# A change to a kernel

A Trainium2 kernel in Tile. Each change is traced through the code before it is run; then its result is given, and at the end why.

## The inputs

From the reference program:

~~~python
D_MODEL = 1024
BATCH = 1
SEQ = 1024
DEPTH = 1
HEAD_DIM = 64
ATTN_GROUPS = ((128, 1), (512, 4), (2048, 16))
ATTN_HEADS_PER_GROUP = 4
ATTN_HEADS = ATTN_HEADS_PER_GROUP * len(ATTN_GROUPS)
ATTN_WIDTH = ATTN_HEADS * HEAD_DIM
BAND_BLOCK = 128
RET_HEADS = 6
RET_QK_DIM = 64
RET_V_DIM = 128
RET_QK_WIDTH = RET_HEADS * RET_QK_DIM
RET_V_WIDTH = RET_HEADS * RET_V_DIM
RET_CHUNK = 128
MEM_LEN = 256
MEM_HEADS = 4
MEM_HEAD_DIM = 128
MEM_WIDTH = MEM_HEADS * MEM_HEAD_DIM
N_BRANCHES = 3
IN_WIDTH = 3 * ATTN_WIDTH + 2 * RET_QK_WIDTH + 2 * RET_V_WIDTH + MEM_WIDTH
D_FF = 2816
CONV_WIDTH = 3
ROPE_THETA = 10000.0
EPS = 1e-6
NEG_INF = -1e30
kernel_name = 'hybrid_dilated_retention_memory_encoder'
_first_inputs = setup_inputs
_narrow_inputs = setup_inputs
~~~

The reference program's inputs, by name, type and shape:

~~~text
x: float32 [1, 1024, 1024]
mem: float32 [1, 256, 1024]
g_mix: float32 [1, 1024]
w_in: float32 [1, 1024, 5120]
w_mem_kv: float32 [1, 1024, 1024]
g_mem: float32 [1, 1024]
ret_decay_fwd: float32 [1, 6]
ret_decay_bwd: float32 [1, 6]
g_ret: float32 [1, 768]
w_proj_attn: float32 [1, 768, 1024]
w_proj_ret: float32 [1, 768, 1024]
w_proj_mem: float32 [1, 512, 1024]
w_gate: float32 [1, 1024, 3072]
b_gate: float32 [1, 3072]
w_out: float32 [1, 1024, 1024]
g_ffn: float32 [1, 1024]
w_up: float32 [1, 1024, 5632]
conv_w: float32 [1, 3, 5632]
conv_b: float32 [1, 5632]
w_down: float32 [1, 2816, 1024]
g_final: float32 [1024]
~~~

## The kernel

This version passes the check below.

~~~python
from contextlib import ExitStack
import numpy as np
import concourse.bass as bass
import concourse.tile as tile
from concourse import mybir
from concourse.masks import make_identity
from concourse._compat import with_exitstack
F32 = mybir.dt.float32
F32R = mybir.dt.float32r
AF = mybir.ActivationFunctionType
ALU = mybir.AluOpType
AX = mybir.AxisListType
P = 128
D = 1024
S = 1024
KT = D // P
NT = S // P
MEM = 256
DFF = 2816
NEG = -1e30
EPS = 1e-6
AH_W = 768
OFF_QA, OFF_KA, OFF_VA = 0, 768, 1536
OFF_QR, OFF_KR, OFF_VR, OFF_GR, OFF_QM = 2304, 2688, 3072, 3840, 4608
HALF = 512
PAIRS = [(g, s) for s in range(2) for g in range(3)]
def shape_tables():
    f32 = np.float32
    inv = f32(10000.0) ** (-(np.arange(0, 64, 2, dtype=f32) / f32(64)))
    ang = np.arange(S, dtype=f32)[:, None] * inv[None, :].astype(f32)
    cos, sin = np.cos(ang).T.astype(f32), np.sin(ang).T.astype(f32)
    cosT = np.tile(cos, (4, 1))
    sinT = np.concatenate([-sin, sin, -sin, sin], 0)
    i = np.arange(P)[:, None]
    j = np.arange(2 * P)[None, :]
    m = np.zeros((P, 7, P), f32)
    m[:, 0:2] = np.where(np.abs(i + 64 - j) <= 64, 0, NEG).reshape(P, 2, P)
    m[:, 2:4] = np.where(np.abs(i - j) <= 64, 0, NEG).reshape(P, 2, P)
    m[:, 4:6] = np.where(np.abs(i + 128 - j) <= 64, 0, NEG).reshape(P, 2, P)
    m[:, 6] = np.where(i // 64 == j[:, :P] // 64, 0, NEG)
    r = np.zeros((P, 4, P), f32)
    c = np.arange(P)
    r[:, 0] = np.maximum(c[None, :] - c[:, None], 0)
    r[:, 1] = np.maximum(c[:, None] - c[None, :], 0)
    r[:, 2] = (c + 1)[None, :]
    r[:, 3] = (P - c)[None, :]
    z = np.zeros((P, 12), f32)
    z[:, :6] = (P - 1 - c)[:, None]
    z[:, 6:] = c[:, None]
    return {
        "t_rope": np.ascontiguousarray(np.stack([cosT, sinT], 1).astype(f32)),
        "t_mask": m,
        "t_ret": r,
        "t_zeta": z,
    }
def merge(a, b):
    out, i, j = [], 0, 0
    while i < len(a) or j < len(b):
        if j >= len(b) or (i < len(a) and i * len(b) <= j * len(a)):
            out.append(a[i])
            i += 1
        else:
            out.append(b[j])
            j += 1
    return out
def run(steps):
    for s in steps:
        s()
def tile_chunks(w, blocks):
    return np.stack([
        w[r0:r0 + nr, c0:c0 + n].reshape(nr // P, P, n).transpose(1, 0, 2).reshape(P, -1)
        for r0, nr, c0, n in blocks
    ])
def mixer_blocks():
    r = []
    for j in range(3):
        r += [("i", 0, D, OFF_QR + P * j, P), ("i", 0, D, OFF_KR + P * j, P),
              ("i", 0, 512, OFF_VR + 256 * j, 256), ("i", 512, 512, OFF_VR + 256 * j, 256),
              ("i", 0, D, OFF_GR + 256 * j, P), ("i", 0, D, OFF_GR + 256 * j + P, P)]
    for g, s in PAIRS:
        r += [("i", 0, D, o + 256 * g + P * s, P) for o in (OFF_QA, OFF_KA, OFF_VA)]
    r += [("i", 0, D, OFF_QM + P * h, P) for h in range(2)]
    r += [("m", 0, D, P * h, P) for h in range(4)]
    r += [("m", 256 * q, 256, 512, 512) for q in range(4)]
    r += [("i", 0, D, OFF_QM + P * h, P) for h in range(2, 4)]
    return r
def mlp_blocks():
    r = []
    for g in range(DFF // 256 + 1):
        if g < DFF // 256:
            for b in (2 * g, 2 * g + 1):
                r += [("u", 0, D, b * P, P), ("u", 0, D, DFF + b * P, P)]
        if g > 0:
            r += [("d", 256 * (g - 1), 256, 0, 512), ("d", 256 * (g - 1), 256, 512, 512)]
    return r
def col_blocks(w, c0, n):
    return tile_chunks(w, [(0, w.shape[0], c0 + P * i, P) for i in range(n)])
def lay_out(i):
    w_in, kv, up, down = (i[n][0] for n in ("w_in", "w_mem_kv", "w_up", "w_down"))
    pick = {"i": w_in, "m": kv, "u": up, "d": down}
    cols = lambda v: np.asarray(v).reshape(-1, P).T
    f, b = i["ret_decay_fwd"][0], i["ret_decay_bwd"][0]
    top = np.arange(P)[:, None] < 64
    vec = [cols(i["g_mix"]), cols(i["g_mem"]), cols(i["g_ret"]), cols(i["b_gate"]), cols(i["g_ffn"]),
           cols(i["conv_w"][0, 0]), cols(i["conv_w"][0, 1]), cols(i["conv_w"][0, 2]), cols(i["conv_b"]),
           np.broadcast_to(f, (P, 6)), np.broadcast_to(b, (P, 6)), np.where(top, f, b)]
    r = {
        "x": i["x"][0], "mem": i["mem"][0],
        "vec": np.concatenate(vec, 1),
        "w_mix": np.concatenate([tile_chunks(pick[t], [blk]) for t, *blk in mixer_blocks()]),
        "w_gate": col_blocks(i["w_gate"][0], 0, 24),
        "w_pa": col_blocks(i["w_proj_attn"][0], 0, 8),
        "w_pr": col_blocks(i["w_proj_ret"][0], 0, 8),
        "w_pm": col_blocks(i["w_proj_mem"][0], 0, 8),
        "w_out": tile_chunks(i["w_out"][0], [(r0, 512, 256 * c, 256) for c in range(4) for r0 in (0, 512)]),
        "w_mlp": np.concatenate([tile_chunks(pick[t], [blk]) for t, *blk in mlp_blocks()]),
        "g_final": i["g_final"],
    }
    r.update(shape_tables())
    return {n: np.ascontiguousarray(v) for n, v in r.items()}
@with_exitstack
def encoder_block(ctx: ExitStack, tc: tile.TileContext, x, mem, vec, w_mix, w_gate, w_pa, w_pr, w_pm,
                  w_out, w_mlp, g_final, t_rope, t_mask, t_ret, t_zeta, out):
    nc = tc.nc
    PS = bass.MemoryType.PSUM
    out = out[0]
    def pool(name, **kw):
        kw.setdefault("bufs", 1)
        return tc.tile_pool(name=name, reuse_waits="tile", **kw)
    cst = ctx.enter_context(tc.tile_pool(name="cst", bufs=1))
    dram = ctx.enter_context(tc.tile_pool(name="dram", bufs=1, space=bass.MemoryType.DRAM))
    ident = cst.tile([P, P], F32, name="ident")
    make_identity(nc, ident)
    vt = cst.tile([P, 248], F32, name="vec")
    gmix, gmem, gret, bgate, gffn = vt[:, 0:8], vt[:, 8:16], vt[:, 16:22], vt[:, 22:46], vt[:, 46:54]
    cw = [vt[:, 54 + 44 * i:98 + 44 * i] for i in range(3)]
    cb = vt[:, 186:230]
    nhalf = cst.tile([P, 16], F32, name="nhalf")
    nc.gpsimd.memset(nhalf, -0.5)
    yr_d = dram.tile([768, S], F32, name="yr_d")
    ya_d = dram.tile([768, S], F32, name="ya_d")
    def mm3(o, lh, ll, rh, rl, first, last, skip=False):
        kw = dict(skip_group_check=True) if skip else {}
        nc.tensor.matmul(o, lh, rh, start=first, stop=False, **kw)
        nc.tensor.matmul(o, lh, rl, start=False, stop=False, **kw)
        nc.tensor.matmul(o, ll, rh, start=False, stop=last, **kw)
    def hilo(hi, lo, src):
        nc.scalar.copy(hi, src)
        nc.vector.tensor_sub(lo, src, hi.bitcast(F32))
    class WStream:
        def __init__(self, wp, specs, ahead=2, raw_bufs=3, bufs=3):
            self.wp, self.specs, self.raw_bufs, self.bufs = wp, specs, raw_bufs, bufs
            self.raw, self.done = [], []
            self.i, self.ahead = 0, ahead
        def _load(self):
            src, a, b = self.specs[len(self.raw)]
            t = self.wp.tile([P, a, b], F32, name="wraw", tag="wraw", bufs=self.raw_bufs)
            nc.sync.dma_start(t, src)
            self.raw.append(t)
        def _prep(self):
            i = len(self.done)
            while len(self.raw) <= i:
                self._load()
            _, a, b = self.specs[i]
            h = self.wp.tile([P, a, b], F32R, name="wh", tag="wh", bufs=self.bufs)
            l = self.wp.tile([P, a, b], F32R, name="wl", tag="wl", bufs=self.bufs)
            hilo(h, l, self.raw[i])
            self.raw[i] = None
            self.done.append((h, l))
        def preload(self, n):
            while len(self.raw) < n:
                self._load()
        def get(self):
            i = self.i
            self.i += 1
            while len(self.raw) < min(i + 1 + self.ahead, len(self.specs)):
                self._load()
            while len(self.done) < min(i + 2, len(self.specs)):
                self._prep()
            r = self.done[i]
            self.done[i] = None
            return r
    def chunk_spec(w, i, kt):
        return (w[i].rearrange("p (k c) -> p k c", k=kt), kt, w.shape[2] // kt)
    def rstd_of(pl, ssq, n, scale, bufs=2):
        r = pl.tile([P, n], F32, name="rstd", tag="rstd", bufs=bufs)
        nc.vector.tensor_scalar(r, ssq, scale, EPS, op0=ALU.mult, op1=ALU.add)
        nc.gpsimd.tensor_tensor(r, r, nhalf[:, :n], op=ALU.pow)
        return r
    def norm_rows(pl, xt, xs):
        ssq = pl.tile([P, 1], F32, name="ssq", tag="ssq", bufs=2)
        nc.scalar.activation(xs, xt, AF.Square, accum_out=ssq)
        r = rstd_of(pl, ssq, 1, 1.0 / D)
        nc.vector.tensor_scalar(xs, xt, r[:, 0:1], None, op0=ALU.mult)
    def to_T(alloc, rows, gain, k, dsth, dstl, kr=None):
        n = len(rows) * P
        pt = alloc()
        kr = k if kr is None else kr
        for i, r in enumerate(rows):
            nc.tensor.transpose(pt[:, i * P:(i + 1) * P], r[:, kr * P:(kr + 1) * P], ident)
        nc.scalar.activation(dsth, pt[:, :n], AF.Copy, scale=gain[:, k:k + 1])
        nc.vector.scalar_tensor_tensor(dstl, pt[:, :n], gain[:, k:k + 1], dsth.bitcast(F32),
                                       op0=ALU.mult, op1=ALU.subtract)
    specs = [chunk_spec(w_mix, i, nr // P) for i, (_, _, nr, _, _) in enumerate(mixer_blocks())]
    order = [(1, w_pr, 6), (0, w_pa, 6), (2, w_pm, 4)]
    for bi, wp_, kt in order:
        gt = [chunk_spec(w_gate, bi * KT + c, KT) for c in range(KT)]
        pr = [chunk_spec(wp_, c, kt) for c in range(KT)]
        specs += gt + pr if bi == 2 else [q for c in range(KT) for q in (gt[c], pr[c])]
    specs += [chunk_spec(w_out, i, 4) for i in range(8)]
    specs += [chunk_spec(w_mlp, i, nr // P) for i, (_, _, nr, _, _) in enumerate(mlp_blocks())]
    W = WStream(ctx.enter_context(pool("w_p")), specs)
    rn = ExitStack()
    n_p = rn.enter_context(pool("n_p", side="right"))
    nTh = [n_p.tile([P, S], F32R, name=f"nTh{k}", tag="n", bufs=16) for k in range(KT)]
    nTl = [n_p.tile([P, S], F32R, name=f"nTl{k}", tag="n", bufs=16) for k in range(KT)]
    pm = ExitStack()
    psA = pm.enter_context(pool("psA", space=PS))
    def acc():
        return psA.tile([P, HALF], F32, name="acc", tag="acc", bufs=3)
    psb = {}
    def small_ps(tag):
        return lambda: psb["pool"].tile([P, HALF], F32, name="ps" + tag, tag=tag, bufs=psb["bufs"][tag])
    pss, pst, psu, psy = (small_ps(t) for t in "stuy")
    def attn_psum(st, name, **bufs):
        psb["pool"] = st.enter_context(pool("ps_" + name, space=PS))
        psb["bufs"] = bufs
    pairs = PAIRS
    com = pm.enter_context(pool("com"))
    rope = com.tile([P, 2, S], F32, name="rope")
    mask = com.tile([P, 7, P], F32, name="mask")
    rett = com.tile([P, 4, P], F32, name="rett")
    zt = com.tile([P, 12], F32, name="zt")
    bp_s = ExitStack()
    attn_psum(bp_s, "ret", s=2, t=1, u=1, y=1)
    with pool("xin") as xp:
        xt = [xp.tile([P, D], F32, name=f"x{t}", tag="x", bufs=8) for t in range(NT)]
        xs = []
        nc.scalar.dma_start(vt, vec)
        for t in range(NT):
            nc.sync.dma_start(xt[t], x[t * P:(t + 1) * P, :])
            if t == 3:
                W.preload(2)
        nc.scalar.dma_start(rope, t_rope)
        nc.gpsimd.dma_start(mask, t_mask)
        nc.gpsimd.dma_start(rett, t_ret)
        nc.gpsimd.dma_start(zt, t_zeta)
        for t in range(NT):
            b = xp.tile([P, D], F32, name=f"xs{t}", tag="xs", bufs=4)
            norm_rows(com, xt[t], b)
            xs.append(b)
            if t % 4 == 3:
                h = t // 4
                for k in range(KT):
                    to_T(pst, xs, gmix, k, nTh[k][:, h * HALF:(h + 1) * HALF],
                         nTl[k][:, h * HALF:(h + 1) * HALF])
                xs = []
    lg = com.tile([P, 18], F32, name="lg")
    nc.vector.tensor_copy(lg, vt[:, 230:248])
    def sm18(nm):
        return com.tile([P, 18], F32, name=nm)
    na, ee, zz, z2, acc_ = (sm18(f"ls{i}") for i in range(5))
    nc.vector.tensor_scalar(na, lg, -1.0, None, op0=ALU.mult)
    nc.vector.tensor_tensor(na, na, lg, op=ALU.min)
    nc.scalar.activation(ee, na, AF.Exp)
    nc.vector.tensor_scalar(zz, ee, 2.0, None, op0=ALU.add)
    nc.vector.reciprocal(zz, zz)
    nc.vector.tensor_mul(zz, zz, ee)
    nc.vector.tensor_mul(z2, zz, zz)
    nc.vector.memset(acc_, 1.0 / 19)
    for m in range(17, 0, -2):
        nc.vector.tensor_mul(acc_, acc_, z2)
        nc.vector.tensor_scalar(acc_, acc_, 1.0 / m, None, op0=ALU.add)
    nc.vector.tensor_mul(acc_, acc_, zz)
    nc.vector.tensor_scalar(lg, lg, 0.0, None, op0=ALU.min)
    nc.vector.scalar_tensor_tensor(lg, acc_, -2.0, lg, op0=ALU.mult, op1=ALU.add)
    zeta = com.tile([P, 12], F32, name="zeta")
    nc.vector.tensor_mul(zeta, zt, lg[:, 0:12])
    nc.scalar.activation(zeta, zeta, AF.Exp)
    gcd = com.tile([P, 6], F32, name="gcd")
    nc.scalar.activation(gcd, lg[:, 12:18], AF.Exp, scale=float(P))
    def proj_T(evac, rh=None, rl=None):
        rh, rl = rh or nTh, rl or nTl
        box = {}
        def half(h):
            if h == 0:
                box["w"] = W.get()
            wh, wl = box["w"]
            ps = acc()
            kt = wh.shape[1]
            for k in range(kt):
                mm3(ps, wh[:, k], wl[:, k], rh[k][:, h * HALF:(h + 1) * HALF],
                    rl[k][:, h * HALF:(h + 1) * HALF], k == 0, k == kt - 1)
            evac(ps, h)
        return [lambda: half(0), lambda: half(1)]
    def perm_out(t, dil, h):
        L = S // dil
        n = HALF // dil
        return t.rearrange("p (r l) -> p r l", r=dil)[:, :, h * n:(h + 1) * n]
    def perm_in(t, dil):
        return t.rearrange("p (l r) -> p r l", r=dil)
    def rotary(dst, dil=1, scale=None):
        def ev(ps, h):
            c = slice(h * HALF, (h + 1) * HALF)
            sw = com.tile([P, HALF], F32, name="sw", tag="sw", bufs=2)
            t = com.tile([P, HALF], F32, name="rt", tag="rt", bufs=1)
            for q in range(4):
                o = q ^ 1
                nc.scalar.copy(sw[q * 32:(q + 1) * 32], ps[o * 32:(o + 1) * 32])
            if scale is None:
                nc.vector.tensor_mul(t, ps, rope[:, 0, c])
                nc.vector.tensor_mul(sw, sw, rope[:, 1, c])
            else:
                nc.vector.scalar_tensor_tensor(t, ps, scale, rope[:, 0, c], op0=ALU.mult, op1=ALU.mult)
                nc.vector.scalar_tensor_tensor(sw, sw, scale, rope[:, 1, c], op0=ALU.mult, op1=ALU.mult)
            nc.vector.tensor_add(perm_out(dst, dil, h), perm_in(t, dil), perm_in(sw, dil))
        return ev
    def copy_T(dst, dil=1):
        def ev(ps, h):
            nc.scalar.copy(perm_out(dst, dil, h), perm_in(ps, dil))
        return ev
    def qk_tile(tag):
        return com.tile([P, S], F32, name=tag, tag=tag, bufs=2)
    def dense_ret(j, st):
        st["q"], st["k"] = qk_tile("q"), qk_tile("k")
        st["v"] = [com.tile([P, NT, P], F32, name="v0", tag="v", bufs=2),
                   st["pool"].tile([P, NT, P], F32, name="v1", tag="v1", bufs=2)]
        a, b = proj_T(rotary(st["q"])), proj_T(rotary(st["k"], scale=0.125))
        steps = [a[0], b[0], a[1], b[1]]
        box = {}
        def vpart(t2):
            if t2 == 0:
                box["w"] = (W.get(), W.get())
            ps = acc()
            for i in range(2):
                t = 2 * t2 + i
                for k in range(KT):
                    wh, wl = box["w"][k // 4]
                    mm3(ps[:, i * 256:(i + 1) * 256], nTh[k][:, t * P:(t + 1) * P], nTl[k][:, t * P:(t + 1) * P],
                        wh[:, k % 4], wl[:, k % 4], k == 0, k == KT - 1)
            for i in range(2):
                nc.scalar.copy(st["v"][i][:, 2 * t2:2 * t2 + 2, :],
                               ps.rearrange("p (a i b) -> p a i b", a=2, i=2)[:, :, i])
        steps += [lambda t2=t2: vpart(t2) for t2 in range(4)]
        st["g"] = None
        def gev(i):
            def ev(ps, h):
                if st["g"] is None:
                    st["g"] = st["pool"].tile([P, 2, S], F32, name="g", tag="g", bufs=1)
                nc.scalar.copy(st["g"][:, i, h * HALF:(h + 1) * HALF], ps)
            return ev
        steps += proj_T(gev(0)) + proj_T(gev(1))
        return steps
    def attn_ret(j, st, bp):
        loc = {}
        def decays():
            dt = loc["dt"] = bp.tile([P, 2, P], F32, name="dt", tag="dt")
            xi = loc["xi"] = bp.tile([P, 2, 2, P], F32, name="xi", tag="xi")
            for i in range(2):
                h = 2 * j + i
                nc.vector.tensor_scalar(dt[:, i], rett[:, 1], lg[:, 6 + h:7 + h], None, op0=ALU.mult)
                nc.vector.scalar_tensor_tensor(dt[:, i], rett[:, 0], lg[:, h:h + 1], dt[:, i],
                                               op0=ALU.mult, op1=ALU.add)
                for d in range(2):
                    nc.scalar.activation(xi[:, i, d], rett[:, 2 + d], AF.Exp, scale=lg[:, 6 * d + h:6 * d + h + 1])
            nc.scalar.activation(dt, dt, AF.Exp)
            loc["kz"] = bp.tile([P, NT, 2, P], F32, name="kz", tag="kz")
            loc["st"] = [bp.tile([P, NT, P], F32, name="stt", tag="st", bufs=2) for _ in range(2)]
            loc["qx"] = [bp.tile([P, S], F32, name="qx", tag="qx", bufs=2) for _ in range(2)]
            loc["yn"] = bp.tile([P, NT, 2, P], F32, name="yn", tag="yn")
            loc["bn"] = bp.tile([P, 2 * NT, 6], F32, name="bn", tag="bn", bufs=2)
            loc["mv"] = bp.tile([P, 2 * NT, 2], F32, name="mv", tag="mv", bufs=2)
        def knat(b):
            ps = pst()
            for i in range(4):
                n = 4 * b + i
                nc.tensor.transpose(ps[:, i * P:(i + 1) * P], st["k"][:, n * P:(n + 1) * P], ident)
            pv = ps.rearrange("p (n c) -> p n c", n=4)
            for i in range(2):
                for d in range(2):
                    z = zeta[:, 6 * d + 2 * j + i:6 * d + 2 * j + i + 1]
                    o = loc["kz"][:, 4 * b:4 * b + 4, i, d * 64:(d + 1) * 64]
                    src = pv[:, :, i * 64:(i + 1) * 64]
                    if d == 0:
                        nc.scalar.activation(o, src, AF.Copy, scale=z)
                    else:
                        nc.vector.tensor_scalar(o, src, z, None, op0=ALU.mult)
        def kv(i, b):
            s_ = loc["st"][i]
            ps = psu()
            for a in range(4):
                n = 4 * b + a
                nc.tensor.matmul(ps[:, a * P:(a + 1) * P], loc["kz"][:, n, i, :], st["v"][i][:, n],
                                 start=True, stop=True)
            pv = ps.rearrange("p (n c) -> p n c", n=4)
            if b == 0:
                nc.gpsimd.memset(s_[0:64, 0, :], 0.0)
                nc.scalar.copy(s_[0:64, 1:5, :], pv[0:64])
                nc.scalar.copy(s_[64:P, 0:3, :], pv[64:P, 1:4])
            else:
                nc.gpsimd.memset(s_[64:P, 7, :], 0.0)
                nc.scalar.copy(s_[0:64, 5:8, :], pv[0:64, 0:3])
                nc.scalar.copy(s_[64:P, 3:7, :], pv[64:P])
        def scan(i):
            s_ = loc["st"][i]
            c = gcd[:, 2 * j + i:2 * j + i + 1]
            for n in range(2, 8):
                m = 7 - n
                nc.vector.scalar_tensor_tensor(s_[0:64, n], s_[0:64, n - 1], c[0:64], s_[0:64, n],
                                               op0=ALU.mult, op1=ALU.add)
                nc.vector.scalar_tensor_tensor(s_[64:P, m], s_[64:P, m + 1], c[64:P], s_[64:P, m],
                                               op0=ALU.mult, op1=ALU.add)
        def qxi(i, d):
            r = slice(64 * i, 64 * i + 64)
            nc.vector.tensor_tensor(
                loc["qx"][i][64 * d:64 * d + 64].rearrange("p (n c) -> p n c", c=P),
                st["q"][r].rearrange("p (n c) -> p n c", c=P),
                loc["xi"][r, i, d][:, None, :].to_broadcast([64, NT, P]), op=ALU.mult)
        def chunk(i, b):
            r = slice(64 * i, 64 * i + 64)
            ps = pss()
            pv = ps.rearrange("p (n c) -> p n c", n=4)
            for a in range(4):
                c = slice((4 * b + a) * P, (4 * b + a + 1) * P)
                nc.tensor.matmul(pv[:, a], st["k"][r, c], st["q"][r, c], start=True, stop=True)
            pr = bp.tile([P, 4, P], F32, name="pr", tag="pr", bufs=2)
            nc.vector.tensor_tensor(pr, pv, loc["dt"][:, i, None].to_broadcast([P, 4, P]), op=ALU.mult)
            yp = psy()
            yv = yp.rearrange("p (n c) -> p n c", n=4)
            for a in range(4):
                n = 4 * b + a
                nc.tensor.matmul(yv[:, a], pr[:, a], st["v"][i][:, n], start=True, stop=False)
                nc.tensor.matmul(yv[:, a], loc["qx"][i][:, n * P:(n + 1) * P], loc["st"][i][:, n, :],
                                 start=False, stop=True)
            yn = loc["yn"]
            nc.scalar.copy(yn[:, 4 * b:4 * b + 4, i], yv)
            for a in range(4):
                n = 4 * b + a
                q = 2 * n + i
                nc.vector.bn_stats(loc["bn"][:, q], yn[:, n, i])
                nc.vector.bn_aggr(loc["mv"][:, q], loc["bn"][:, q])
        def finish0():
            loc["r"] = rstd_of(bp, loc["mv"][:, :, 1], 2 * NT, 1.0)
            nc.scalar.activation(st["g"], st["g"], AF.Silu)
        def finish(b):
            yn = loc["yn"]
            pt = [pst(), pst()]
            for a in range(4):
                n = 4 * b + a
                for i in range(2):
                    q = 2 * n + i
                    nc.vector.tensor_scalar(yn[:, n, i], yn[:, n, i], loc["mv"][:, q, 0:1], loc["r"][:, q:q + 1],
                                            op0=ALU.subtract, op1=ALU.mult)
                    nc.tensor.transpose(pt[i][:, a * P:(a + 1) * P], yn[:, n, i], ident)
            for i in range(2):
                h = 2 * j + i
                o = bp.tile([P, HALF], F32, name="yo", tag="yo", bufs=2)
                nc.vector.scalar_tensor_tensor(o, pt[i], gret[:, h:h + 1], st["g"][:, i, b * HALF:(b + 1) * HALF],
                                               op0=ALU.mult, op1=ALU.mult)
                nc.gpsimd.dma_start(yr_d[h * P:(h + 1) * P, b * HALF:(b + 1) * HALF], o)
        steps = [decays, lambda: knat(0), lambda: knat(1)]
        for i in range(2):
            steps += [lambda i=i: kv(i, 0), lambda i=i: kv(i, 1), lambda i=i: scan(i)]
            steps += [lambda i=i: (qxi(i, 0), qxi(i, 1))]
        steps += [lambda i=i, b=b: chunk(i, b) for b in range(2) for i in range(2)]
        steps += [finish0]
        return steps, [lambda: None, lambda: finish(0), lambda: finish(1)]
    DIL = (1, 4, 16)
    def dense_attn(g, s, st):
        st["q"], st["k"] = qk_tile("q"), qk_tile("k")
        st["v"] = com.tile([P, S], F32, name="va", tag="v", bufs=2)
        return (proj_T(rotary(st["q"], DIL[g])) + proj_T(rotary(st["k"], DIL[g]))
                + proj_T(copy_T(st["v"], DIL[g])))
    def tiles_of(g):
        r = []
        for t in range(8):
            if g == 0:
                k0 = min(max(128 * t - 64, 0), S - 256)
                m = 2 if t == 0 else (4 if t == 7 else 0)
                r.append((128 * t, k0, 2, m))
            elif g == 1:
                r.append((128 * t, 256 * (t // 2), 2, 2 + 2 * (t % 2)))
            else:
                r.append((128 * t, 128 * t, 1, 6))
        return r
    def attn_dil(g, s, st, ap_, stats):
        loc = {}
        til = tiles_of(g)
        starts = sorted({t[1] + P * i for t in til for i in range(t[2])})
        vslot = {c: i for i, c in enumerate(starts)}
        dil = DIL[g]
        def begin():
            loc["V"] = ap_.tile([P, 11, P], F32, name="V", tag="V")
            loc["U"] = ap_.tile([P, S], F32, name="U", tag="U", bufs=4)
            loc["nm"] = ap_.tile([P, 2, 8], F32, name="nm", tag="nm", bufs=6)
            loc["l"] = ap_.tile([P, 2, 8], F32, name="l", tag="l", bufs=6)
        def vnat(b):
            ps = pst()
            cs = starts[4 * b:4 * b + 4]
            for i, c in enumerate(cs):
                nc.tensor.transpose(ps[:, i * P:(i + 1) * P], st["v"][:, c:c + P], ident)
            n = len(cs)
            nc.scalar.copy(loc["V"][:, 4 * b:4 * b + n], ps[:, :n * P].rearrange("p (a b) -> p a b", a=n))
        def tile_s(u_):
            tp, i = divmod(u_, 2)
            w = til[0][2] * P
            nk = til[0][2]
            ps = pss()
            sm = ap_.tile([P, 2, w], F32, name="sm", tag="sm", bufs=3)
            nm, l = loc["nm"], loc["l"]
            r = slice(64 * i, 64 * i + 64)
            for a in range(2):
                q0, k0, _, _ = til[2 * tp + a]
                nc.tensor.matmul(ps[:, a * w:(a + 1) * w], st["q"][r, q0:q0 + P], st["k"][r, k0:k0 + w],
                                 start=True, stop=True)
            for a in range(2):
                t = 2 * tp + a
                mi = til[t][3]
                mk = mask[:, mi:mi + nk].rearrange("p a b -> p (a b)")
                nc.vector.tensor_tensor_reduce(out=sm[:, a], in0=ps[:, a * w:(a + 1) * w], in1=mk, scale=-0.125,
                                               scalar=3e38, op0=ALU.add, op1=ALU.min,
                                               accum_out=nm[:, i, t:t + 1])
            for a in range(2):
                t = 2 * tp + a
                nc.scalar.activation(sm[:, a], sm[:, a], AF.Exp, bias=nm[:, i, t:t + 1], scale=-1.0,
                                     accum_out=l[:, i, t:t + 1])
            rl = ap_.tile([P, 2], F32, name="rl", tag="rl", bufs=3)
            nc.vector.reciprocal(rl, l[:, i, 2 * tp:2 * tp + 2])
            for a in range(2):
                nc.vector.tensor_scalar(sm[:, a], sm[:, a], rl[:, a:a + 1], None, op0=ALU.mult)
            loc[u_] = sm
        def tile_o(u_):
            tp, i = divmod(u_, 2)
            nk = til[0][2]
            sm = loc.pop(u_)
            ps = pst()
            pv = ps[:, :2 * nk * P].rearrange("p (k t q) -> p k t q", t=2, k=nk)
            for a in range(2):
                for k in range(nk):
                    nc.tensor.transpose(pv[:, k, a], sm[:, a, k * P:(k + 1) * P], ident)
            pt = ap_.tile([P, nk, 2, P], F32, name="pt_s", tag="pt_s", bufs=2)
            (nc.scalar.copy if u_ % 2 else nc.vector.tensor_copy)(pt, pv)
            if u_ % 4 == 0:
                loc["u"] = psu()
            u = loc["u"]
            for a in range(2):
                t = 2 * tp + a
                k0 = til[t][1]
                c = slice((t % 4) * P, (t % 4 + 1) * P)
                for k in range(nk):
                    nc.tensor.matmul(u[64 * i:64 * i + 64, c], loc["V"][:, vslot[k0 + k * P], 64 * i:64 * i + 64],
                                     pt[:, k, a], start=k == 0, stop=k == nk - 1)
            if u_ % 4 == 3:
                b = u_ // 4
                if dil == 1:
                    nc.scalar.copy(loc["U"][:, b * HALF:(b + 1) * HALF], u)
                else:
                    unperm(loc["U"], u, dil, b)
        def tail():
            stats[g] = (loc["U"], loc["nm"], loc["l"])
        def second(t):
            if t >= 0:
                tile_o(t)
            if t + 2 < 8:
                tile_s(t + 2)
        steps = [begin] + [lambda b=b: vnat(b) for b in range((len(starts) + 3) // 4)]
        steps += [lambda t=t: second(t) for t in range(-2, 8)] + [tail]
        return steps
    def unperm(dst, u, dil, b):
        nr = dil // 2
        o = dst.rearrange("p (l r) -> p r l", r=dil)[:, b * nr:(b + 1) * nr, :]
        nc.scalar.copy(o, u.rearrange("p (r l) -> p r l", r=nr))
    def combine(s, stats, ap_):
        loc = {}
        def lse():
            loc["lse"] = ap_.tile([P, 3, 2, 8], F32, name="lse", tag="lse")
            for g in range(3):
                nc.vector.tensor_copy(loc["lse"][:, g], stats[g][2])
            nc.scalar.activation(loc["lse"], loc["lse"], AF.Ln)
            for g in range(3):
                nc.vector.tensor_sub(loc["lse"][:, g], loc["lse"][:, g], stats[g][1])
            loc["L"] = []
        def bcast(g):
            L = ap_.tile([P, S], F32, name="L", tag="L", bufs=3)
            for b in range(2):
                W2 = ap_.tile([P, 4, 2, 64], F32, name="lw", tag="sm", bufs=3)
                nc.vector.tensor_copy(W2, loc["lse"][:, g, :, 4 * b:4 * b + 4].rearrange("p h t -> p t h")
                                      [:, :, :, None].to_broadcast([P, 4, 2, 64]))
                ps = pst()
                for a in range(4):
                    t = 4 * b + a
                    nc.tensor.transpose(ps[:, a * P:(a + 1) * P],
                                        W2[:, a].rearrange("p a b -> p (a b)"), ident)
                if DIL[g] == 1:
                    nc.scalar.copy(L[:, b * HALF:(b + 1) * HALF], ps)
                else:
                    unperm(L, ps, DIL[g], b)
            loc["L"].append(L)
        def comb(h):
            c = slice(h * HALF, (h + 1) * HALF)
            L = [t[:, c] for t in loc["L"]]
            m = ap_.tile([P, HALF], F32, name="cm", tag="sm", bufs=3)
            z = ap_.tile([P, HALF], F32, name="cz", tag="sm", bufs=3)
            nc.vector.tensor_tensor(m, L[0], L[1], op=ALU.max)
            nc.vector.tensor_tensor(m, m, L[2], op=ALU.max)
            for g in range(3):
                nc.vector.tensor_sub(L[g], L[g], m)
                nc.scalar.activation(L[g], L[g], AF.Exp)
            nc.vector.tensor_add(z, L[0], L[1])
            nc.vector.tensor_add(z, z, L[2])
            nc.vector.reciprocal(z, z)
            for g in range(3):
                U = stats[g][0]
                nc.vector.tensor_mul(L[g], L[g], z)
                nc.vector.tensor_mul(U[:, c], U[:, c], L[g])
        def store():
            for g in range(3):
                k = 2 * g + s
                nc.gpsimd.dma_start(ya_d[k * P:(k + 1) * P, :], stats[g][0])
        return [lse] + [lambda g=g: bcast(g) for g in range(3)] + [lambda: comb(0), lambda: comb(1), store]
    def mem_norm(ap_, st):
        rows = []
        for t in range(2):
            a = ap_.tile([P, D], F32, name="ma", tag="L", bufs=3)
            nc.sync.dma_start(a, mem[t * P:(t + 1) * P, :])
            ssq = com.tile([P, 1], F32, name="ssq", tag="ssq", bufs=2)
            junk = com.tile([P, D], mybir.dt.bfloat16, name="junk", tag="rt")
            nc.scalar.activation(junk, a, AF.Square, accum_out=ssq)
            r = rstd_of(com, ssq, 1, 1.0 / D)
            nc.vector.tensor_scalar(a, a, r[:, 0:1], None, op0=ALU.mult)
            rows.append(a)
        st["mh"] = ap_.tile([P, KT, MEM], F32R, name="mh", tag="mh")
        st["ml"] = ap_.tile([P, KT, MEM], F32R, name="ml", tag="ml")
        for k in range(KT):
            to_T(pst, rows, gmem, k, st["mh"][:, k], st["ml"][:, k])
    def mem_kv(st):
        def km(h):
            if h == 0:
                st["km"] = com.tile([P, 4, MEM], F32, name="km", tag="v", bufs=2)
                st["vm"] = com.tile([P, 2, HALF], F32, name="vm", tag="v", bufs=2)
            wh, wl = W.get()
            ps = acc()
            for k in range(KT):
                mm3(ps[:, :MEM], wh[:, k], wl[:, k], st["mh"][:, k], st["ml"][:, k], k == 0, k == KT - 1)
            nc.scalar.copy(st["km"][:, h], ps[:, :MEM])
        def vm(q):
            wh, wl = W.get()
            if q == 0:
                st["vps"] = [acc(), acc()]
            for t in range(2):
                for k in range(2):
                    kk = 2 * q + k
                    mm3(st["vps"][t], st["mh"][:, kk, t * P:(t + 1) * P], st["ml"][:, kk, t * P:(t + 1) * P],
                        wh[:, k], wl[:, k], kk == 0, kk == KT - 1)
                if q == 3:
                    nc.scalar.copy(st["vm"][:, t], st["vps"][t])
        return [lambda h=h: km(h) for h in range(4)], [lambda q=q: vm(q) for q in range(4)]
    def attn_mem(h, st, cp, ym):
        loc = {}
        sc = float(P) ** -0.5
        def tile_s(b):
            ps = pss()
            pv = ps.rearrange("p (t m) -> p t m", t=2)
            for a in range(2):
                t = 2 * b + a
                nc.tensor.matmul(pv[:, a], st["qm"][h][:, t * P:(t + 1) * P], st["km"][:, h], start=True, stop=True)
            mx = cp.tile([P, 2], F32, name="mx", tag="mx", bufs=3)
            l = cp.tile([P, 2], F32, name="lm", tag="lm", bufs=3)
            pr = cp.tile([P, 2, MEM], F32, name="pm", tag="pm", bufs=3)
            nc.vector.tensor_reduce(mx, pv, axis=AX.X, op=ALU.max)
            nc.vector.tensor_scalar(mx, mx, -sc, None, op0=ALU.mult)
            for a in range(2):
                nc.scalar.activation(pr[:, a], pv[:, a], AF.Exp, bias=mx[:, a:a + 1], scale=sc,
                                     accum_out=l[:, a:a + 1])
            nc.vector.reciprocal(l, l)
            for a in range(2):
                nc.vector.tensor_scalar(pr[:, a], pr[:, a], l[:, a:a + 1], None, op0=ALU.mult)
            loc[b] = pr
        def tile_o(b):
            pr = loc.pop(b)
            ps = pst()
            pv = ps.rearrange("p (k t q) -> p k t q", k=2, t=2)
            for a in range(2):
                for k in range(2):
                    nc.tensor.transpose(pv[:, k, a], pr[:, a, k * P:(k + 1) * P], ident)
            pt = cp.tile([P, 2, 2, P], F32, name="ptm", tag="ptm", bufs=3)
            nc.vector.tensor_copy(pt, pv)
            if b % 2 == 0:
                loc["u"] = psu()
            u = loc["u"]
            c = slice((b % 2) * 256, (b % 2 + 1) * 256)
            for k in range(2):
                nc.tensor.matmul(u[:, c], st["vm"][:, k, h * P:(h + 1) * P],
                                 pt[:, k].rearrange("p t q -> p (t q)"), start=k == 0, stop=k == 1)
            if b % 2 == 1:
                nc.scalar.copy(ym[h][:, (b // 2) * HALF:(b // 2 + 1) * HALF], u)
        return ([lambda: tile_s(0), lambda: tile_s(1)]
                + [lambda b=b: (tile_o(b), tile_s(b + 2) if b + 2 < 4 else None) for b in range(4)])
    bp = bp_s.enter_context(pool("ret"))
    rst = [{"pool": bp} for _ in range(3)]
    ast = [dict() for _ in pairs]
    run(dense_ret(0, rst[0]))
    carry = []
    for j in range(3):
        de = dense_ret(j + 1, rst[j + 1]) if j < 2 else dense_attn(*pairs[0], ast[0])
        main, late = attn_ret(j, rst[j], bp)
        run(merge(de, carry + main))
        carry = late
    run(carry)
    bp_s.close()
    ap_s = ExitStack()
    attn_psum(ap_s, "dil", s=2, t=2, u=1)
    ap_ = ap_s.enter_context(pool("dil"))
    stats = {}
    carry = []
    cm_ = {}
    for i, (g, s) in enumerate(pairs):
        at = carry + attn_dil(g, s, ast[i], ap_, stats)
        carry = []
        if i + 1 < len(pairs):
            de = dense_attn(*pairs[i + 1], ast[i + 1])
            if i == 1:
                de = de + [lambda: mem_norm(ap_, cm_)]
        else:
            cm_["qm"] = [qk_tile("qk"[h % 2]) for h in range(4)]
            km_steps, vm_steps = mem_kv(cm_)
            de = []
            for h in range(2):
                de += proj_T(copy_T(cm_["qm"][h]))
            de += km_steps
        run(merge(de, at))
        if g == 2:
            carry = combine(s, dict(stats), ap_)
    run(merge(vm_steps, carry))
    ap_s.close()
    ym_s = ExitStack()
    ym_p = ym_s.enter_context(pool("ym_p", side="right"))
    ym = [ym_p.tile([P, S], F32, name=f"ym{h}", tag="ym", bufs=4) for h in range(4)]
    cp_s = ExitStack()
    attn_psum(cp_s, "crs", s=2, t=2, u=1)
    cp = cp_s.enter_context(pool("crs"))
    for h in range(4):
        de = proj_T(copy_T(cm_["qm"][h + 2])) if h < 2 else []
        run(merge(de, attn_mem(h, cm_, cp, ym)))
    cp_s.close()
    pm.close()
    pg = ExitStack()
    psG = pg.enter_context(pool("psG", space=PS))
    def accg():
        return psG.tile([P, HALF], F32, name="accg", tag="accg", bufs=8)
    mg_p = ctx.enter_context(pool("mg"))
    mg = [mg_p.tile([P, S], F32, name=f"mg{c}", tag="mg", bufs=8) for c in range(KT)]
    gs = ExitStack()
    y_p = gs.enter_context(pool("y_p"))
    def y_tile(tag):
        return y_p.tile([P, S], F32R, name=tag, tag=tag, bufs=6)
    def gemm(w, rh, rl, h):
        wh, wl = w
        kt = wh.shape[1]
        ps = accg()
        c = slice(h * HALF, (h + 1) * HALF)
        for k in range(kt):
            mm3(ps, wh[:, k], wl[:, k], rh[k][:, c], rl[k][:, c], k == 0, k == kt - 1)
        return ps
    def gate_half(w, bi, c, h, sg):
        ps = gemm(w, nTh, nTl, h)
        nc.scalar.activation(sg, ps, AF.Sigmoid, bias=bgate[:, bi * KT + c:bi * KT + c + 1])
    mgh = mgl = None
    for bi, _, kt in order:
        yd = {0: ya_d, 1: yr_d, 2: None}[bi]
        yh, yl = [], []
        for k in range(kt):
            if yd is not None:
                r = W.wp.tile([P, S], F32, name="yraw", tag="wraw", bufs=3)
                nc.sync.dma_start(r, yd[k * P:(k + 1) * P, :])
            else:
                r = ym[k]
            a, b = y_tile("yh"), y_tile("yl")
            hilo(a, b, r)
            yh.append(a)
            yl.append(b)
        sgs = {}
        if bi == 2:
            for c in range(KT):
                w = W.get()
                t = (y_p.tile([P, S], F32, name="sgc", tag="yh" if c < 2 else "yl", bufs=6) if c < 4
                     else ym_p.tile([P, S], F32, name="sgc", tag="ym", bufs=4))
                for h in range(2):
                    gate_half(w, bi, c, h, t[:, h * HALF:(h + 1) * HALF])
                sgs[c] = t
            mgh = [n_p.tile([P, S], F32R, name=f"mgh{k}", tag="n", bufs=16) for k in range(KT)]
            mgl = [n_p.tile([P, S], F32R, name=f"mgl{k}", tag="n", bufs=16) for k in range(KT)]
        for c in range(KT):
            hs = [slice(h * HALF, (h + 1) * HALF) for h in range(2)]
            if bi == 2:
                sg = [sgs[c][:, s] for s in hs]
            else:
                w = W.get()
                sg = []
                for h in range(2):
                    t = y_p.tile([P, HALF], F32, name="sg", tag="sg", bufs=4)
                    gate_half(w, bi, c, h, t)
                    sg.append(t)
            w = W.get()
            for h in range(2):
                ps = gemm(w, yh, yl, h)
                m = mg[c][:, hs[h]]
                if bi == order[0][0]:
                    nc.vector.tensor_mul(m, ps, sg[h])
                else:
                    nc.vector.tensor_mul(sg[h], ps, sg[h])
                    nc.vector.tensor_add(m, m, sg[h])
                if bi == 2:
                    hilo(mgh[c][:, hs[h]], mgl[c][:, hs[h]], m)
    gs.close()
    ym_s.close()
    pg.close()
    po = ExitStack()
    psO = po.enter_context(pool("psO", space=PS))
    n2_p = ctx.enter_context(pool("n2_p"))
    n2h = [n2_p.tile([P, S], F32R, name=f"n2h{k}", tag="n2", bufs=16) for k in range(KT)]
    n2l = [n2_p.tile([P, S], F32R, name=f"n2l{k}", tag="n2", bufs=16) for k in range(KT)]
    h_p = po.enter_context(pool("h_p"))
    ssq = h_p.tile([P, NT, 4], F32, name="ssq")
    h_t = [mg_p.tile([P, D], F32, name=f"h{t}", tag="mg", bufs=8) for t in range(NT)]
    def pto():
        return psO.tile([P, HALF], F32, name="pto", tag="pto", bufs=2)
    for t in range(NT):
        nc.sync.dma_start(h_t[t], x[t * P:(t + 1) * P, :])
    for c in range(4):
        ws = (W.get(), W.get())
        rs = []
        tiles = {}
        def out_part(t, ks):
            if t not in tiles:
                tiles[t] = psO.tile([P, 256], F32, name="pso", tag="pso", bufs=6)
            for k in ks:
                wh, wl = ws[k // 4]
                mm3(tiles[t], mgh[k][:, t * P:(t + 1) * P], mgl[k][:, t * P:(t + 1) * P], wh[:, k % 4], wl[:, k % 4],
                    k == 0, k == KT - 1)
        for t in range(NT):
            if c == 0 and t % 4 == 0:
                for u in range(t, t + 4):
                    out_part(u, range(KT - 2))
            out_part(t, range(KT - 2, KT) if c == 0 else range(KT))
            ps = tiles.pop(t)
            hc = h_t[t][:, 256 * c:256 * (c + 1)]
            nc.vector.tensor_add(hc, hc, ps)
            junk = h_p.tile([P, 256], mybir.dt.bfloat16, name="junk", tag="junk", bufs=2)
            nc.scalar.activation(junk, hc, AF.Square, accum_out=ssq[:, t, c:c + 1])
            if c == 3:
                r = h_p.tile([P, 1], F32, name="hss", tag="hss", bufs=2)
                nc.vector.tensor_reduce(r, ssq[:, t], axis=AX.X, op=ALU.add)
                rs.append(rstd_of(h_p, r, 1, 1.0 / D, bufs=5))
                if t % 4 == 3:
                    s_ = slice((t // 4) * HALF, (t // 4 + 1) * HALF)
                    for q in range(2):
                        rows = []
                        for i in range(4):
                            b = h_p.tile([P, HALF], F32, name="hs", tag="hs", bufs=4)
                            nc.vector.tensor_scalar(b, h_t[t - 3 + i][:, q * HALF:(q + 1) * HALF], rs[i][:, 0:1],
                                                    None, op0=ALU.mult)
                            rows.append(b)
                        for k in range(4 * q, 4 * q + 4):
                            to_T(pto, rows, gffn, k, n2h[k][:, s_], n2l[k][:, s_], k - 4 * q)
                    rs = []
    rn.close()
    po.close()
    psF = ctx.enter_context(pool("psF", space=PS))
    f_p = ctx.enter_context(pool("f_p", side="right"))
    NB = DFF // P
    gfin = f_p.tile([P, D], F32, name="gfin")
    nc.gpsimd.dma_start(gfin, bass.AP(tensor=g_final.tensor, offset=g_final.offset, ap=[[0, P], [1, D]]))
    def up_conv(col):
        w = W.get()
        wh, wl = w
        ps = psF.tile([P, S], F32, name="psup", tag="psup", bufs=3)
        for h in range(2):
            c = slice(h * HALF, (h + 1) * HALF)
            for k in range(KT):
                mm3(ps[:, c], wh[:, k], wl[:, k], n2h[k][:, c], n2l[k][:, c], k == 0, k == KT - 1)
        t = f_p.tile([P, S], F32, name="cv", tag="cv", bufs=4)
        nc.scalar.activation(t, ps, AF.Identity, bias=cb[:, col:col + 1], scale=cw[1][:, col:col + 1])
        nc.vector.scalar_tensor_tensor(t[:, 1:S], ps[:, 0:S - 1], cw[0][:, col:col + 1], t[:, 1:S],
                                       op0=ALU.mult, op1=ALU.add)
        nc.vector.scalar_tensor_tensor(t[:, 0:S - 1], ps[:, 1:S], cw[2][:, col:col + 1], t[:, 0:S - 1],
                                       op0=ALU.mult, op1=ALU.add)
        return t
    def mlp_up(gI):
        r = []
        for i in range(2):
            b = 2 * gI + i
            a = up_conv(b)
            nc.scalar.activation(a, a, AF.Silu)
            bb = up_conv(NB + b)
            nc.vector.tensor_mul(bb, a, bb)
            gh = f_p.tile([P, S], F32R, name="gh", tag="gh", bufs=4)
            gl = f_p.tile([P, S], F32R, name="gl", tag="gl", bufs=4)
            hilo(gh, gl, bb)
            r.append((gh, gl))
        return r
    def mlp_down(g, last):
        ws = (W.get(), W.get())
        for t in range(NT):
            pd = psF.tile([P, S], F32, name="psdl", tag="psup", bufs=3) if last else None
            for h in range(2):
                wh, wl = ws[h]
                c = slice(h * HALF, (h + 1) * HALF)
                ps = pd[:, c] if last else psF.tile([P, HALF], F32, name="psd", tag="psd", bufs=2)
                for k in range(2):
                    mm3(ps, g[k][0][:, t * P:(t + 1) * P], g[k][1][:, t * P:(t + 1) * P], wh[:, k], wl[:, k],
                        k == 0, k == 1)
                if not last:
                    nc.vector.tensor_add(h_t[t][:, c], h_t[t][:, c], ps)
            if last:
                o = f_p.tile([P, D], F32, name="o", tag="cv", bufs=4)
                ssq = f_p.tile([P, 1], F32, name="ssq", tag="ssq", bufs=2)
                nc.vector.tensor_add(h_t[t], h_t[t], pd)
                nc.scalar.activation(o, h_t[t], AF.Square, accum_out=ssq)
                r = rstd_of(f_p, ssq, 1, 1.0 / D)
                nc.vector.scalar_tensor_tensor(o, h_t[t], r[:, 0:1], gfin, op0=ALU.mult, op1=ALU.mult)
                nc.sync.dma_start(out[t * P:(t + 1) * P, :], o)
    prev = None
    for gI in range(NB // 2 + 1):
        cur = mlp_up(gI) if gI < NB // 2 else None
        if prev is not None:
            mlp_down(prev, gI == NB // 2)
        prev = cur
_OUTS = [((1, 1024, 1024), 'float32')]
def kernel(**inputs):
    import numpy as _np
    import concourse.bacc as _bacc
    import concourse.tile as _tile
    from concourse import mybir as _mybir
    from concourse.bass_utils import run_bass_kernel_spmd as _run
    nc = _bacc.Bacc("TRN2", target_bir_lowering=False, num_devices=1)
    arrays, args = {}, []
    for name, a in lay_out({n: _np.asarray(v) for n, v in inputs.items()}).items():
        arrays[f"in_{name}_dram"] = a
        args.append(nc.dram_tensor(f"in_{name}_dram", a.shape, _mybir.dt.from_np(a.dtype), kind="ExternalInput").ap())
    for i, (shape, dtype) in enumerate(_OUTS):
        dt = _mybir.dt.from_np(_np.dtype(dtype))
        args.append(nc.dram_tensor(f"out_{i}_dram", shape, dt, kind="ExternalOutput").ap())
    with _tile.TileContext(nc) as tc:
        encoder_block(tc, *args)
    r = _run(nc, [arrays], core_ids=[0])
    got = tuple(r.results[0][f"out_{i}_dram"] for i in range(len(_OUTS)))
    return got[0]
~~~

## The check

Each version is built for the chip and then run in the instruction-level simulator with its race detector on. The run must end, and the outputs must be finite and agree with the reference within bounds. A version can fail by a data race, a semaphore race, a deadlock, NaN or inf, wrong values, a read of memory that it has not written, or a refusal by the build. The simulator fills memory that was never written with NaN and refuses most reads of bytes that still belong to an earlier tile. Tile gives a tile its slot at its first write; tiles of one tag take their slots in the order in which the code first writes them, while other ready work may be reordered; a deadlock over slots is found when the kernel is built.

## Change 1, to the kernel above

~~~diff
--- before.py
+++ after.py
@@ -73,12 +73,13 @@
     ])
 def mixer_blocks():
     r = []
-    for j in range(3):
-        r += [("i", 0, D, OFF_QR + P * j, P), ("i", 0, D, OFF_KR + P * j, P),
-              ("i", 0, 512, OFF_VR + 256 * j, 256), ("i", 512, 512, OFF_VR + 256 * j, 256),
-              ("i", 0, D, OFF_GR + 256 * j, P), ("i", 0, D, OFF_GR + 256 * j + P, P)]
-    for g, s in PAIRS:
-        r += [("i", 0, D, o + 256 * g + P * s, P) for o in (OFF_QA, OFF_KA, OFF_VA)]
+    qkv = lambda j: [("i", 0, D, OFF_QR + P * j, P), ("i", 0, D, OFF_KR + P * j, P),
+                     ("i", 0, 512, OFF_VR + 256 * j, 256), ("i", 512, 512, OFF_VR + 256 * j, 256)]
+    gate = lambda j: [("i", 0, D, OFF_GR + 256 * j + P * i, P) for i in range(2)]
+    dil = lambda g, s: [("i", 0, D, o + 256 * g + P * s, P) for o in (OFF_QA, OFF_KA, OFF_VA)]
+    r += qkv(0) + qkv(1) + gate(0) + qkv(2) + gate(1) + dil(*PAIRS[0]) + gate(2)
+    for g, s in PAIRS[1:]:
+        r += dil(g, s)
     r += [("i", 0, D, OFF_QM + P * h, P) for h in range(2)]
     r += [("m", 0, D, P * h, P) for h in range(4)]
     r += [("m", 256 * q, 256, 512, 512) for q in range(4)]
@@ -123,6 +124,7 @@
                   w_out, w_mlp, g_final, t_rope, t_mask, t_ret, t_zeta, out):
     nc = tc.nc
     PS = bass.MemoryType.PSUM
+    ctx.enter_context(tc.manual_schedule(engines={mybir.EngineType.PE}))
     out = out[0]
     def pool(name, **kw):
         kw.setdefault("bufs", 1)
@@ -252,7 +254,7 @@
             if t % 4 == 3:
                 h = t // 4
                 for k in range(KT):
-                    to_T(pst, xs, gmix, k, nTh[k][:, h * HALF:(h + 1) * HALF],
+                    to_T((pst, pss, psu, pss, psy)[k % 5], xs, gmix, k, nTh[k][:, h * HALF:(h + 1) * HALF],
                          nTl[k][:, h * HALF:(h + 1) * HALF])
                 xs = []
     lg = com.tile([P, 18], F32, name="lg")
@@ -341,7 +343,8 @@
             for i in range(2):
                 nc.scalar.copy(st["v"][i][:, 2 * t2:2 * t2 + 2, :],
                                ps.rearrange("p (a i b) -> p a i b", a=2, i=2)[:, :, i])
-        steps += [lambda t2=t2: vpart(t2) for t2 in range(4)]
+        return steps + [lambda t2=t2: vpart(t2) for t2 in range(4)]
+    def dense_ret_gate(st):
         st["g"] = None
         def gev(i):
             def ev(ps, h):
@@ -349,8 +352,7 @@
                     st["g"] = st["pool"].tile([P, 2, S], F32, name="g", tag="g", bufs=1)
                 nc.scalar.copy(st["g"][:, i, h * HALF:(h + 1) * HALF], ps)
             return ev
-        steps += proj_T(gev(0)) + proj_T(gev(1))
-        return steps
+        return proj_T(gev(0)) + proj_T(gev(1))
     def attn_ret(j, st, bp):
         loc = {}
         def decays():
@@ -442,29 +444,27 @@
         def finish0():
             loc["r"] = rstd_of(bp, loc["mv"][:, :, 1], 2 * NT, 1.0)
             nc.scalar.activation(st["g"], st["g"], AF.Silu)
-        def finish(b):
+        def finish(b, i):
             yn = loc["yn"]
-            pt = [pst(), pst()]
+            h = 2 * j + i
+            pt = pst()
             for a in range(4):
                 n = 4 * b + a
-                for i in range(2):
-                    q = 2 * n + i
-                    nc.vector.tensor_scalar(yn[:, n, i], yn[:, n, i], loc["mv"][:, q, 0:1], loc["r"][:, q:q + 1],
-                                            op0=ALU.subtract, op1=ALU.mult)
-                    nc.tensor.transpose(pt[i][:, a * P:(a + 1) * P], yn[:, n, i], ident)
-            for i in range(2):
-                h = 2 * j + i
-                o = bp.tile([P, HALF], F32, name="yo", tag="yo", bufs=2)
-                nc.vector.scalar_tensor_tensor(o, pt[i], gret[:, h:h + 1], st["g"][:, i, b * HALF:(b + 1) * HALF],
-                                               op0=ALU.mult, op1=ALU.mult)
-                nc.gpsimd.dma_start(yr_d[h * P:(h + 1) * P, b * HALF:(b + 1) * HALF], o)
+                q = 2 * n + i
+                nc.vector.tensor_scalar(yn[:, n, i], yn[:, n, i], loc["mv"][:, q, 0:1], loc["r"][:, q:q + 1],
+                                        op0=ALU.subtract, op1=ALU.mult)
+            for a in range(4):
+                nc.tensor.transpose(pt[:, a * P:(a + 1) * P], yn[:, 4 * b + a, i], ident)
+            o = bp.tile([P, HALF], F32, name="yo", tag="yo", bufs=2)
+            nc.vector.scalar_tensor_tensor(o, pt, gret[:, h:h + 1], st["g"][:, i, b * HALF:(b + 1) * HALF],
+                                           op0=ALU.mult, op1=ALU.mult)
+            nc.gpsimd.dma_start(yr_d[h * P:(h + 1) * P, b * HALF:(b + 1) * HALF], o)
         steps = [decays, lambda: knat(0), lambda: knat(1)]
         for i in range(2):
             steps += [lambda i=i: kv(i, 0), lambda i=i: kv(i, 1), lambda i=i: scan(i)]
             steps += [lambda i=i: (qxi(i, 0), qxi(i, 1))]
         steps += [lambda i=i, b=b: chunk(i, b) for b in range(2) for i in range(2)]
-        steps += [finish0]
-        return steps, [lambda: None, lambda: finish(0), lambda: finish(1)]
+        return steps, [finish0, lambda: None] + [lambda b=b, i=i: finish(b, i) for b in range(2) for i in range(2)]
     DIL = (1, 4, 16)
     def dense_attn(g, s, st):
         st["q"], st["k"] = qk_tile("q"), qk_tile("k")
@@ -703,6 +703,7 @@
     carry = []
     for j in range(3):
         de = dense_ret(j + 1, rst[j + 1]) if j < 2 else dense_attn(*pairs[0], ast[0])
+        de = de + dense_ret_gate(rst[j])
         main, late = attn_ret(j, rst[j], bp)
         run(merge(de, carry + main))
         carry = late
~~~

### Trace

1. The hunks, in order.
 - `mixer_blocks`: reorders the 18 retention blocks and the first dilated triple. DRAM layout and the `specs` order both come from this function.
 - `tc.manual_schedule(engines={mybir.EngineType.PE})`: entered on `ctx` before any pool.
 - x-stage `to_T`: the allocator rotates over PSUM tags t, s, u, s, y.
 - `dense_ret`: loses its gate half, which becomes `dense_ret_gate(st)` (tag `g`, bufs=1, and `acc`).
 - `finish(b, i)`: one `pst()` tile instead of two; scalings first, then four transposes.
 - `finish0`: moves from `main` to `late`.
 - Driver: `de = de + dense_ret_gate(rst[j])`.

2. Does each consumer get its own weight block? `run(dense_ret(0, ...))` has steps a[0], b[0], a[1], b[1], four vparts. It gets q, k, then two v blocks: `qkv(0)`. For j=0, `de` is `dense_ret(1)` plus gate of `rst[0]`: `qkv(1)`, `gate(0)`. For j=1: `qkv(2)`, `gate(1)`. For j=2: `dense_attn(*pairs[0])` takes three, then two gates: `dil(*PAIRS[0])`, `gate(2)`. The new list is `qkv(0)+qkv(1)+gate(0)+qkv(2)+gate(1)+dil(PAIRS[0])+gate(2)`, followed by `PAIRS[1:]`. The sequences agree. The count is 12+6+18 = 36, as before. Only `de` and `run(dense_ret(0))` call `W.get` here, and `merge` keeps the order of `de`.

3. Gate columns: the old ones were `OFF_GR + 256*j` and `+P`; the new form `256*j + P*i` for i=0,1 gives the same. `proj_T(gev(0)) + proj_T(gev(1))` stores them at `g[:, 0]` and `g[:, 1]`, which `finish` reads as `st["g"][:, i, ...]` with h=2j+i. These match.

4. Weight slots: `wh`/`wl` have 3 buffers. With q at get 0 and k at get 1, done reaches 2. The vpart's first get prepares block 3 into block 0's slot, whose last reader a[1] came earlier. The second get prepares 4 into block 1's slot, after b[1]. The first gate get (4) prepares 5 into v block 2's slot, after the last vpart. The next gate get prepares 6 into v block 3's slot, also free. All chunks are 1024 elements per partition, so slot sizes stay put.

5. Tag `g`, bufs=1: can the gate of j+1 want the slot while `finish` of j still comes later in program order? Take j=1. `de` has 8+4 = 12 steps; `carry` has 6 and `main` has 3+8+4 = 15, so b has 21. `merge` emits a[i] once `i*21 <= j*12`. The first gate step is i=8, 168 <= 12j, so j>=14: the six carry steps are past. For j=2, `de` has 6+4 = 10; i=6 needs 126 <= 10j, j=13. Also past. For j=0 the carry is empty. So every reader of the old `g` precedes the new first write.

6. Is `g` full before `finish0` applies Silu? All four gate halves of `rst[j]` run in iteration j's `run(merge(...))`; `finish0` of j is first in the carry of j+1, or in `run(carry)` for j=2, before `bp_s.close()`. `st["g"] = None` is set when `dense_ret_gate` is called, before `gev` runs, and never reset for that dictionary. Written before read.

7. `finish0` also reads `loc["mv"][:, :, 1]`. Its 16 columns come from chunk(i,b): q=2n+i with n=0..7 and i=0,1, all in `main` of j. `mv` has 2 buffers; `yn` has one, and the next `yn` is first written in chunk(0,0) of j+1, after the carry. `decays` of j+1 creates new objects in its own `loc`.

8. `finish(b, i)`: for b=0,i=0 it scales n=0..3 at q=0,2,4,6 and transposes `yn[:, 4*b+a, 0]`; for b=1,i=1, n=4..7 at q=9..15 odd. Each (n,i) is scaled once across the four calls. The `yr_d` tiles cover h=2j,2j+1 and both halves. Coverage is complete.

9. The important new constraint is PE order following the code. Would any PE instruction need a slot held by a tile whose later accesses stand behind it? The old `pt = [pst(), pst()]` with t=1 interleaved two tiles on one slot; that is exactly such a case, and it is gone: each call now writes and drains one. The remaining places need checking.
 - x stage: k=0..7 gives t,s,u,s,y,t,s,u; each tile is read by its ACT and DVE pair before reuse. Tags s=2, t=1, u=1, y=1 with acc=3 make 8 banks. `xs` has 4 slots, all read by the eight k before rows 4..7.
 - Retention: knat, kv and chunk each drain their own t, u, s, y tile.
 - Dilated: `u` opens at u_%4==0 and drains at 3, before the next. `sm` has 3 slots; `second(t)` does tile_o(t) before tile_s(t+2). The `combine` carry precedes the next pair.
 - `vps` holds two of three `acc`; the merged carry uses only `pst`.
 - Memory attention: tile_s(0), tile_s(1), then o before s; `pm` has 3, `u` one per two b.

10. Later phases. `accg` tiles are used singly. In bi==2, `yh` holds 4 plus sgc c=0,1, which is 6; `yl` the same; the `ym` slots are free after `hilo`. In w_out, c==0 opens tiles t..t+3, four of six `pso`, and drains them before t=4 opens more. `hs` has 4 slots, consumed by four `to_T` before the next q. In the MLP, `gh` has 4: prev 2 plus cur 2, with the older pair read in the preceding `mlp_down`. `psup` 3×2 banks plus `psd` 2 is 8. Program order is feasible throughout.

11. Long-lived com tags: v of `dense_ret(2)` is written in j=1 and takes the slot of v(0), last read in j=0. The `q` and `k` tags behave the same. `km` takes pair 4's old slot; `vm` takes pair 5's, after its vnat steps.

12. Accumulation: program order keeps each start/stop group in a bank sequential, as in vpart, where the second half's start comes after the first half's last matmul. The Trainium skill, PSUM page, says a start clears bits for the whole bank, not data; the completed half is unaffected. New operands: transposes still read SBUF and write PSUM; GpSimd touches only SBUF statistics and DMA.

13. The code behind `manual_schedule` and its `engines` argument is not shown in the printed lines. The context closes after all pools, at function exit. That is a residual risk only.

14. Weighing: no fault was found. The riskiest access is the gate's first write to the single `g` slot beside the previous `finish`; `run(merge(de, carry + main))` with the gate at the end of `de` closes it. For PE order, `pt = pst()` per call removes the cyclic slot need of the old `pt` pair. The forecast is a pass.

Verdict before the run: it passes the check (chance of passing: 88 in 100).

### Result

The version passed the check.

## Why change 1 passed

A near version deadlocked:

~~~text
DeadlockException: Deadlock detected!
Tile g_1333 (needed by I-1334, InstTensorCopy from kernel.py::351) is waiting for a slot of tag 'g' (without tag= or offset=, a tile's tag is its name) of pool 'ret' (bufs=1); all of that tag's slots are held by g_751.
Tile wh_1593 (needed by I-1595, InstTensorCopy from kernel.py::149) is waiting for a slot of tag 'wh' (without tag= or offset=, a tile's tag is its name) of pool 'w_p' (bufs=3); all of that tag's slots are held by wh_1304, wh_1438, wh_1529.
[cut]
~~~

From that version to this one (the hunks that bear on the fault; one other is left out):

~~~diff
--- before.py
+++ after.py
@@ -74,10 +74,11 @@
 def mixer_blocks():
     r = []
-    for j in range(3):
-        r += [("i", 0, D, OFF_QR + P * j, P), ("i", 0, D, OFF_KR + P * j, P),
-              ("i", 0, 512, OFF_VR + 256 * j, 256), ("i", 512, 512, OFF_VR + 256 * j, 256),
-              ("i", 0, D, OFF_GR + 256 * j, P), ("i", 0, D, OFF_GR + 256 * j + P, P)]
-    for g, s in PAIRS:
-        r += [("i", 0, D, o + 256 * g + P * s, P) for o in (OFF_QA, OFF_KA, OFF_VA)]
+    qkv = lambda j: [("i", 0, D, OFF_QR + P * j, P), ("i", 0, D, OFF_KR + P * j, P),
+                     ("i", 0, 512, OFF_VR + 256 * j, 256), ("i", 512, 512, OFF_VR + 256 * j, 256)]
+    gate = lambda j: [("i", 0, D, OFF_GR + 256 * j + P * i, P) for i in range(2)]
+    dil = lambda g, s: [("i", 0, D, o + 256 * g + P * s, P) for o in (OFF_QA, OFF_KA, OFF_VA)]
+    r += qkv(0) + qkv(1) + gate(0) + qkv(2) + gate(1) + dil(*PAIRS[0]) + gate(2)
+    for g, s in PAIRS[1:]:
+        r += dil(g, s)
     r += [("i", 0, D, OFF_QM + P * h, P) for h in range(2)]
     r += [("m", 0, D, P * h, P) for h in range(4)]
@@ -343,5 +344,6 @@
                 nc.scalar.copy(st["v"][i][:, 2 * t2:2 * t2 + 2, :],
                                ps.rearrange("p (a i b) -> p a i b", a=2, i=2)[:, :, i])
-        steps += [lambda t2=t2: vpart(t2) for t2 in range(4)]
+        return steps + [lambda t2=t2: vpart(t2) for t2 in range(4)]
+    def dense_ret_gate(st):
         st["g"] = None
         def gev(i):
@@ -351,6 +353,5 @@
                 nc.scalar.copy(st["g"][:, i, h * HALF:(h + 1) * HALF], ps)
             return ev
-        steps += proj_T(gev(0)) + proj_T(gev(1))
-        return steps
+        return proj_T(gev(0)) + proj_T(gev(1))
     def attn_ret(j, st, bp):
         loc = {}
@@ -444,20 +445,19 @@
             loc["r"] = rstd_of(bp, loc["mv"][:, :, 1], 2 * NT, 1.0)
             nc.scalar.activation(st["g"], st["g"], AF.Silu)
-        def finish(b):
+        def finish(b, i):
             yn = loc["yn"]
-            pt = [pst(), pst()]
+            h = 2 * j + i
+            pt = pst()
             for a in range(4):
                 n = 4 * b + a
-                for i in range(2):
-                    q = 2 * n + i
-                    nc.vector.tensor_scalar(yn[:, n, i], yn[:, n, i], loc["mv"][:, q, 0:1], loc["r"][:, q:q + 1],
-                                            op0=ALU.subtract, op1=ALU.mult)
-                    nc.tensor.transpose(pt[i][:, a * P:(a + 1) * P], yn[:, n, i], ident)
-            for i in range(2):
-                h = 2 * j + i
-                o = bp.tile([P, HALF], F32, name="yo", tag="yo", bufs=2)
-                nc.vector.scalar_tensor_tensor(o, pt[i], gret[:, h:h + 1], st["g"][:, i, b * HALF:(b + 1) * HALF],
-                                               op0=ALU.mult, op1=ALU.mult)
-                nc.gpsimd.dma_start(yr_d[h * P:(h + 1) * P, b * HALF:(b + 1) * HALF], o)
+                q = 2 * n + i
+                nc.vector.tensor_scalar(yn[:, n, i], yn[:, n, i], loc["mv"][:, q, 0:1], loc["r"][:, q:q + 1],
+                                        op0=ALU.subtract, op1=ALU.mult)
+            for a in range(4):
+                nc.tensor.transpose(pt[:, a * P:(a + 1) * P], yn[:, 4 * b + a, i], ident)
+            o = bp.tile([P, HALF], F32, name="yo", tag="yo", bufs=2)
+            nc.vector.scalar_tensor_tensor(o, pt, gret[:, h:h + 1], st["g"][:, i, b * HALF:(b + 1) * HALF],
+                                           op0=ALU.mult, op1=ALU.mult)
+            nc.gpsimd.dma_start(yr_d[h * P:(h + 1) * P, b * HALF:(b + 1) * HALF], o)
         steps = [decays, lambda: knat(0), lambda: knat(1)]
         for i in range(2):
@@ -465,6 +465,5 @@
             steps += [lambda i=i: (qxi(i, 0), qxi(i, 1))]
         steps += [lambda i=i, b=b: chunk(i, b) for b in range(2) for i in range(2)]
-        steps += [finish0]
-        return steps, [lambda: None, lambda: finish(0), lambda: finish(1)]
+        return steps, [finish0, lambda: None] + [lambda b=b, i=i: finish(b, i) for b in range(2) for i in range(2)]
     DIL = (1, 4, 16)
     def dense_attn(g, s, st):
@@ -705,4 +704,5 @@
     for j in range(3):
         de = dense_ret(j + 1, rst[j + 1]) if j < 2 else dense_attn(*pairs[0], ast[0])
+        de = de + dense_ret_gate(rst[j])
         main, late = attn_ret(j, rst[j], bp)
         run(merge(de, carry + main))
~~~

The place most likely to break is tag `g`, `bufs=1`, once `manual_schedule` holds PE to code order (read from the call's argument; the builder's code is not printed). In the near version `dense_ret(1)` holds its gate steps and runs in the j=0 merge. Its first gate copy needs the slot of tile 0's `g`, but `finish` of tile 0, the last reader, is carried to j=1. Its transposes stand on PE behind the gate matmuls, which fill the three `acc` slots while their copies wait. That matches the message: `g_1333` waits on `g_751` in pool `ret`; the `wh_1593` wait is likely a consequence, weights held by PE work that cannot run.

Here `de = de + dense_ret_gate(rst[j])` writes the gate of j in iteration j, behind the carry. At j=1 the first gate step needs 14 steps of the other list, at j=2 13, and the carry is 6. `mixer_blocks` is reordered to match, and `finish0` moves into `late`, after all four gate halves.

The original kernel has the early gate but leaves PE free to be reordered, which likely protected it. The near version also keeps `pt = [pst(), pst()]` on a one-slot tag with interleaved transposes, a second likely cycle that the printed message does not name; one `pst()` per `finish` removes it.

On a chip. No chip run of this version is shown, and a pass in the simulator leaves that open.

The trace in hindsight. The forecast was right. Step 5 decided it, with the merge recounted as 21 against 12 at j=1 and 21 against 10 at j=2; step 9 named the second cycle, `pt = [pst(), pst()]`, which the passing version does not have. Step 4 is false where it says "The first gate get (4)" and that the next gate get "prepares 6 into v block 3's slot": get 4 is the q block of `qkv(1)`, the first gate get is 8 and prepares block 9 into block 6's slot, and the next prepares 10 into block 7's slot. Its "All chunks are 1024 elements per partition" holds for the `mixer_blocks` chunks but not for all that follow: `w_pr` and `w_pa` chunks have 768 and `w_pm` chunks 512, and the slots stay sized to the largest. The slot argument survives. Step 13 left the effect of `manual_schedule` open; the result settles that the build accepts it and finds no cycle. Step 9 rested on reading it as PE code order, a guess that the near run supports.

To carry over. When an engine is pinned to code order, check for each one-slot tag that every reader of the old tile, and the pinned work those readers wait on, comes before the new tile's first write in the merged step order, and that no two tiles of a one-slot PSUM tag are filled in turns.
